# A change to a kernel

A Trainium2 kernel in raw Bass. Each change is traced through the code before it is run; then its result is given, and at the end why.

## The inputs

From the reference program:

~~~python
D_MODEL = 1024
BATCH = 1
SEQ = 512
DEPTH = 2
DEC_BATCH = 8
DEC_SEQ = 1
PAST_LEN = 1024
PAGE_SIZE = 128
HEAD_DIM = 64
ROT_DIM = HEAD_DIM // 4
ROPE_THETA = 500000.0
NSA_HEADS = 8
NSA_GROUPS = 2
NSA_HPG = NSA_HEADS // NSA_GROUPS
CMP_STRIDE = 16
CMP_BLOCK = 2 * CMP_STRIDE
SEL_BLOCK = 64
TOP_N = 16
WINDOW = 512
SB_HEADS = 4
FOX_HEADS = 4
FORGET_BIAS_INIT = 3.0
Q_BLOCK = 128
NSA_W = NSA_HEADS * HEAD_DIM
NSA_KV_W = NSA_GROUPS * HEAD_DIM
SB_W = SB_HEADS * HEAD_DIM
FOX_W = FOX_HEADS * HEAD_DIM
N_IN = NSA_W + 6 * NSA_KV_W + 3 * NSA_HEADS + 3 * SB_W + 3 * FOX_W + FOX_HEADS + 3 * D_MODEL
D_FF = ((8 * D_MODEL + 3 * 256 - 1) // (3 * 256)) * 256
SEL_FORCE_SCORE = 1.0e4
NEG_INF = -1.0e30
RMS_EPS = 1e-6
kernel_name = 'nsa_stickbreak_fox_hybrid_step'
~~~

The reference program's inputs, by name, type and shape:

~~~text
x_prompt: float32 [1, 512, 1024]
x_sample: float32 [8, 1, 1024]
cache_nsa_cmp_kv: float32 [2, 80, 128, 2, 2, 64]
cache_nsa_sel_kv: float32 [2, 80, 128, 2, 2, 64]
cache_sb_kv: float32 [2, 80, 128, 2, 4, 64]
cache_fox_kv: float32 [2, 80, 128, 2, 4, 64]
cache_fox_logf: float32 [2, 80, 128, 4]
state_nsa_win_kv: float32 [2, 8, 512, 2, 2, 64]
page_table: int32 [8, 8]
norm_mix_g: float32 [2, 1024]
norm_ffn_g: float32 [2, 1024]
norm_final_g: float32 [1024]
w_in: float32 [2, 1024, 5916]
b_forget: float32 [2, 4]
cmp_pos: float32 [2, 32, 64]
w_cmp_k: float32 [2, 2048, 64]
w_cmp_v: float32 [2, 2048, 64]
w_up_nsa: float32 [2, 512, 1024]
w_up_sb: float32 [2, 256, 1024]
w_up_fox: float32 [2, 256, 1024]
w_out: float32 [2, 1024, 1024]
w_ffn_gate: float32 [2, 1024, 2816]
w_ffn_up: float32 [2, 1024, 2816]
w_ffn_down: float32 [2, 2816, 1024]
~~~

## The kernel

This version passes the check below. Parts that the changes do not touch are left out, as marked.

~~~python
import concourse.bass as bass
from concourse import mybir
from contextlib import ExitStack
import numpy as np
P = 128
D = 1024
KD = D // P
SEQ, NS = 512, 8
T = SEQ + NS
H2 = T // 2
TT = SEQ // P
DEPTH = 2
PAST, PAGE = 1024, 128
NPG = PAST // PAGE
# ... lines 15 to 22 left out
DFF = 2816
NF = DFF // P
# ... lines 25 to 29 left out
NT = 22
# ... lines 31 to 34 left out
NATV = (SELV, WINV, SBV, SBV + 1, FXV, FXV + 1)
# ... lines 36 to 45 left out
CHUNKS = ([("in", c) for c in range(6)] + [("cmp", 0)]
# ... lines 47 to 49 left out
RING = 3
# ... lines 51 to 57 left out
USLOTS = 6
# ... lines 59 to 66 left out
_fx = TURNS.index((("fxk", 0, 0), 0))
# ... lines 68 to 71 left out
BEHIND = CHUNKS.index(("mg", 0, 0))
CMPT = 4 * NS
def in_order():
    dec = [("sc", 0), ("sc", 1), ("sc", 2)]
    last = {u[0]: n for n, (u, j) in enumerate(TURNS) if u[0][0] != "p"}
# ... lines 77 to 100 left out
    cutoff = parts.index(("turn", 41, 0))
# ... lines 102 to 116 left out
def w_dmas(ch):
    return {"cmp": 2, "up": 4, "ffn": 2}.get(ch[0], {("in", 0): 8, ("in", 2): 2}.get(ch, 1))
def u_dmas(u):
    return {"cmp": 4, "selk": 8, "selv": 8, "wink": 1, "winv": 1}.get(u[0], 4)
def layer_counts():
    items = len(ITEMS)
    ksteps = CMPT + len(TURNS)
    c = dict(sq_ready=2 * KD, sq_used=2 * KD, rs_ready=2, h_ready=2 * KD, x_upd=2 * KD,
# ... lines 125 to 128 left out
             kt_ps=ksteps, kt_ev=ksteps, kt_ea=CMPT, cs_ps=16, cs_ev=8, cvs_ps=2, cvs_ev=2,
             s_ps=items, nm_ready=items, exp_done=items, rr_ready=items, p_scaled=items, pt_ps=2 * items,
             pt_ev_a=items, pt_ev_d=items, pv_done=2 * len(SOFT), o_ev=8,
             sbz_ps=4, sb_ln=4, sb_sp=4, sbc_ps=4, sb_w=4, sb_pv=4,
             smm=sum(KSTEPS[u[0]] for u in UNITS[:NKU] if u[0] in ("selk", "wink", "fxk", "sbk")),
             sc_ps=1, sc_nm=1, sc_exp=1, sc_p=1, pg_ps=1, drop=1, snew=3, s_ev=4, s_nm=3, s_exp=3, s_p=3,
# ... lines 135 to 141 stand in the diff
    ALU, ACT, AX = mybir.AluOpType, mybir.ActivationFunctionType, mybir.AxisListType
    PER = layer_counts()
    ctx = ExitStack()
    with ctx:
        def sb(name, shape, dt=f32):
            return ctx.enter_context(nc.sbuf_tensor(name, shape, dt))
        xT = sb("xT", [P, KD, T])
        hT = sb("hT", [P, KD, T])
        PT = sb("PT", [P, NT, T])
        ring = sb("ring", [P, RING, 4096])
        ARENA = 6500
        arena = sb("arena", [P, ARENA])
        units = sb("units", [P, USLOTS, 1024])
        vnat = sb("vnat", [P, len(NATV), TT, P])
# ... lines 156 to 190 left out
        ps = ctx.enter_context(nc.psum_tensor("ps", [P, 8, 512], f32))
        def ar(at, *shape):
            n = int(np.prod(shape))
            v = arena[:, at:at + n]
            if len(shape) == 1:
                return v
            names = "abcd"[:len(shape)]
            return v.rearrange(f"p ({' '.join(names)}) -> p {' '.join(names)}", **dict(zip(names, shape)))
        posn = ar(5120, DEPTH, P)[0:STRIDE]
        sq, rs, rinv = ar(0, 2, T), ar(2 * T, T), ar(3 * T, T)
        ropet, knat, natS = ar(0, T), ar(T, len(NATV) + 2, TT * P), ar(T + 7 * 512 + 512, len(NAT), P)
        KC = arena[:, 0:4 * 8 * 162].rearrange("p (v g m n) -> p v g m n", v=2, g=G, m=8)
        W_OWN, W_POS = 2 * PAST // STRIDE, (2 * PAST + SEQ) // STRIDE
        cvT = ar(5184, 2, NCS)
        WC = [ring[:, 0, 1024 * j:1024 * (j + 1)].rearrange("p (m e) -> p m e", m=STRIDE) for j in range(2)]
        PTb = ring[:, 0, :].rearrange("p (a b c) -> p a b c", a=2, b=TT)
        Pb = ring[:, 2, 0:2048].rearrange("p (a b c) -> p a b c", a=2, b=2)
        zt, spb, wb = (ring[:, 0, i * 1280:(i + 1) * 1280] for i in range(3))
        SS, PTs, SW, PTw = ar(0, 1025), ar(1028, NPG, 64), ar(1544, 513), ar(2060, 4, 64)
        SF, PTf = ar(2320, 1025), ar(3348, NPG, 32)
        za, zsp, zw = ar(3604, 256), ar(3860, 256), ar(4116, NPG, 32)
        acc = ar(0, 256)
        ZS = arena[64:96, 0:1024]
        LFP = ar(4880, 512)[0:NS * NPG]
        KT = ar(5396, 2, 512)
        sg = [vnat[:, :, :, :].rearrange("p a b c -> p (a b c)")[:, i * T:(i + 1) * T] for i in range(2)]
        dg = ar(4372, 3, 64)[0:64]
        DM, pcT, t17 = ar(4564, 160)[0:NS], ar(4724, 64)[0:64], ar(4788, 4, 20)[0:64]
        UP = ar(0, 12, T)
        FT = ar(0, 7, H2)
# ... lines 221 to 226 stand in the diff
            a, n = CONST[name]
            return cst[0:rows, a:a + n]
        identb, mcausal, mstrict, mcmpb = (maskb[:, i * P:(i + 1) * P] for i in range(4))
        ident, rot = C("ident"), C("rot")
        o0 = CONST["upper"][0]
        cum_fwd = cst[:, o0:o0 + 4 * P]
        o1 = CONST["ones"][0]
        cum_bwd = cst[:, o1:o1 + 8 * P]
        sems = {}
        for name in list(PER) + ["const_in", "const_ok", "xt_ps", "xt_in", "y_ps", "y_ev", "y_dma", "win_dma", "pg_in",
                                 "post_ps", "dve_chain", "act_chain", "init_z"] \
# ... lines 238 to 244 stand in the diff
            if "layer" not in regs.setdefault(eng.engine, {}):
                regs[eng.engine].update(layer=eng.alloc_register("layer"), value=eng.alloc_register("wait_value"))
            eng.reg_mov(regs[eng.engine]["layer"], l)
            return Layer(0)
        def count(eng, l, per, n):
# ... lines 250 to 255 left out
        def at(eng, name, l, n):
            assert n >= 1, name
            return count(eng, l, PER[name], n + CREDIT.get(name, 0) + BASE.get(name, 0))
        def apart(eng):
            value = regs[eng.engine]["value"]
            eng.reg_add(value, value, 1)
            eng.reg_mul(value, value, 2)
        chunk_read, up, mg, ou = {}, 0, 0, 0
        for n, ch in enumerate(CHUNKS):
            k = ch[0]
            chunk_read[n] = {"in": lambda: ("proj_ps", (4, 8, None, 14, 18, 22)[ch[1]]), "cmp": lambda: ("cs_ps", 16),
# ... lines 267 to 273 stand in the diff
            cnt[n % RING] += 16 * w_dmas(ch)
            w_at.append(cnt[n % RING])
        w_per = cnt
        u_at, cnt, last_in = [], [0] * USLOTS, {}
        for n, u in enumerate(UNITS):
            cnt[n % USLOTS] += 16 * u_dmas(u)
# ... lines 280 to 290 left out
        def weights_in(eng, l, ch):
            n = CHUNKS.index(ch)
            eng.wait_ge(sems[f"w{n % RING}"], count(eng, l, w_per[n % RING], w_at[n]))
            return ring[:, n % RING, :]
        def unit_in(eng, l, u):
            n = UNITS.index(u)
            eng.wait_ge(sems[f"u{n % USLOTS}"], count(eng, l, u_per[n % USLOTS], u_at[n]))
            return units[:, n % USLOTS, :]
        def half(ap):
            return ap.rearrange("p (h t) -> p h t", h=2)
        def pair(b):
            return ps[:, b:b + 2, 0:H2]
        block = ctx.enter_context(nc.Block())
        @block.sync
        def _(sp):
            dma = sp.dma_start
            dma(cst[:, :], A["consts"][:, 0:NKEEP]).then_inc(sems["const_in"], 16)
            dma(hT[:, :, :].rearrange("p a b -> p (a b)")[:, 0:NCONST - NKEEP], A["consts"][:, NKEEP:NCONST]).then_inc(sems["const_in"], 16)
            dma(ar(0, TT, D), A["x_prompt"][0].rearrange("(t p) d -> p t d", p=P)).then_inc(sems["const_in"], 16)
            dma(ar(TT * D, D)[0:NS], A["x_sample"].rearrange("b s d -> (b s) d")).then_inc(sems["const_in"], 16)
# ... lines 311 to 319 left out
            def load_chunk(l, n):
                ch = CHUNKS[n]
                m = (n - RING) % NCH
                if n in (BEHIND, BEHIND + 1):
                    sp.wait_ge(sems["sb_pv"], at(sp, "sb_pv", Layer(0), 4))
                sp.wait_ge(sems[chunk_read[m][0]], at(sp, chunk_read[m][0], Layer(0 if n >= RING else -1), chunk_read[m][1]))
                slot, sem = ring[:, n % RING, :], sems[f"w{n % RING}"]
# ... lines 327 to 329 left out
                if ch == ("in", 0):
# ... lines 331 to 334 left out
                elif ch == ("in", 2):
# ... lines 336 to 338 left out
                elif ch[0] == "in":
                    c0 = (0, 512, 1024, 1304, 1816, 2328)[ch[1]]
# ... lines 341 to 367 left out
            def load_unit(l, n):
# ... lines 369 to 371 left out
                slot, sem = units[:, n % USLOTS, :], sems[f"u{n % USLOTS}"]
# ... lines 373 to 375 left out
                def pages_known(first, n):
                    for k in range(first // 2, (first + n) // 2):
                        if k not in held:
                            held.add(k)
# ... lines 380 to 389 left out
                if kind == "fxk" and h == 1:
                    first = page(b * NPG)
                    if b == 0:
                        sp.wait_ge(sems["cvs_ps"], at(sp, "cvs_ps", Layer(0), 2))
                    for i in range(b * NPG, (b + 1) * NPG):
                        pg = page(i) if i > b * NPG else first
# ... lines 396 to 401 left out
                else:
# ... lines 403 to 408 left out
                    first = page(b * NPG + h * k)
                    free()
                    for j in range(k):
                        pg = page(b * NPG + h * k + j) if j else first
# ... lines 413 to 417 left out
            with sp.Fori(0, DEPTH) as l:
# ... lines 419 to 421 left out
                for n in range(RING + 3):
# ... lines 423 to 425 left out
                for n in range(RING + 3, BEHIND):
# ... lines 427 to 429 left out
                for n in range(BEHIND, NCH):
                    load_chunk(l, n)
            sp.wait_ge(sems["win_dma"], 16 * DEPTH)
        @block.tensor
        def _(pe):
# ... lines 435 to 442 stand in the diff
                if k >= 2:
                    pe.wait_ge(sems["x_upd"], k - 1)
                for t in range(TT):
                    tp(ps[:, 2 * (k % 2), t * P:(t + 1) * P], ar(0, TT, D)[:, t, k * P:(k + 1) * P], P)
                tp(ps[:, 2 * (k % 2) + 1, 0:NS], ar(TT * D, D)[0:NS, k * P:(k + 1) * P], NS).then_inc(sems["xt_ps"], 1)
# ... lines 448 to 450 left out
            def norm(l, w):
                pe.wait_ge(sems["x_upd"], count(pe, l, PER["x_upd"], w * KD + KD - 2))
                for k in range(KD):
                    pe.wait_ge(sems["sq_ready"], at(pe, "sq_ready", l, w * KD + k + 1))
                    mm(ps[:, 0, 0:H2], C("ones")[:, 0:P], sq[:, k % 2, 0:H2], start=k == 0, stop=k == KD - 1)
                    mm(ps[:, 1, 0:H2], C("ones")[:, 0:P], sq[:, k % 2, H2:T], start=k == 0, stop=k == KD - 1).then_inc(sems["sq_used"], 1)
            def tile(b, pairs, before=lambda k: None):
                n = len(pairs)
                for k, (w, a) in enumerate(pairs):
                    before(k)
                    mm(ps[:, b, 0:H2], w, a[:, 0:H2], start=k == 0, stop=k == n - 1)
                    last = mm(ps[:, b + 1, 0:H2], w, a[:, H2:T], start=k == 0, stop=k == n - 1)
                return last
            def project(l):
                def post(i):
                    pe.wait_ge(sems["proj_ev"], at(pe, "proj_ev", l, i + 1))
                    if i in ROPE:
                        r = ROPE.index(i)
# ... lines 469 to 472 left out
                        mm(ps[:, 4, 0:H2], rot, PT[:, i, 0:H2], start=True, stop=True)
                        mm(ps[:, 5, 0:H2], rot, PT[:, i, H2:T], start=True, stop=True).then_inc(sems["rot_ps"], 1)
                def nat(i):
                    if i not in NAT:
                        return
                    n = NAT.index(i)
                    if i in ROPE:
                        pe.wait_ge(sems["rope_done"], at(pe, "rope_done", l, ROPE.index(i) + 1))
                    if n >= 2:
                        pe.wait_ge(sems["nat_ev"], at(pe, "nat_ev", l, n - 1))
                    for t in range(TT):
                        last = tp(ps[:, 6 + n % 2, t * P:(t + 1) * P], PT[:, i, t * P:(t + 1) * P], P)
                    last.then_inc(sems["nat_ps"], 1)
                for i in range(NT):
                    c = i // 4 if i < 8 else 2 if i < 10 else 3 + (i - 10) // 4
                    w = weights_in(pe, l, ("in", c)).rearrange("p (k n) -> p k n", k=KD)
# ... lines 489 to 491 left out
                    for k in range(KD):
                        if i == 0:
                            pe.wait_ge(sems["h_ready"], at(pe, "h_ready", l, k + 1))
                        mm(ps[:, 2 * (i % 2), 0:H2], w[:, k, j * P:(j + 1) * P], hT[:, k, 0:H2], start=k == 0, stop=k == KD - 1)
                        last = mm(ps[:, 2 * (i % 2) + 1, 0:H2], w[:, k, j * P:(j + 1) * P], hT[:, k, H2:T], start=k == 0, stop=k == KD - 1)
                    last.then_inc(sems["proj_ps"], 1)
                    if i == WINV:
                        pe.wait_ge(sems["rope_done"], at(pe, "rope_done", l, ROPE.index(WINK)))
                        for t in range(TT):
                            for k in range(KD):
                                mm(ps[:, 5, 264 + 28 * t:292 + 28 * t], hT[:, k, t * P:(t + 1) * P], w[:, k, 256:284], start=k == 0, stop=k == KD - 1)
                        for k in range(KD):
                            last = mm(ps[0:NS, 4, 264:292], hT[:, k, SEQ:T], w[:, k, 256:284], start=k == 0, stop=k == KD - 1)
# ... lines 505 to 676 left out
            def turn_s(l, n):
                u, j = TURNS[n]
                if u[0] == "lf":
                    pe.wait_ge(sems["lf_in"], at(pe, "lf_in", l, PER["lf_in"]))
# ... lines 681 to 688 left out
                bank = ps[:, 4, :]
# ... lines 690 to 771 left out
            def value_s(l, b, h):
# ... lines 773 to 787 left out
                bank = ps[:, 4 + 3 * (b % 2), :]
# ... lines 789 to 796 left out
                fox.then_inc(sems["v_fox"], 1)
                stick.then_inc(sems["v_sb"], 1)
                sel.then_inc(sems["v_sel"], 1)
# ... lines 800 to 818 left out
            def merge(l):
# ... lines 820 to 822 left out
                for hf in range(2):
                    w = weights_in(pe, l, ("up", hf))
                    for br in range(3):
                        k0 = (0, 4, 6)[br]
                        for c in range(4):
                            if n >= 4:
                                pe.wait_ge(sems["mt_ev"], at(pe, "mt_ev", l, n - 3))
                            tile(2 * (n % 4), [(w[:, (k0 + k) * 512 + c * P:(k0 + k) * 512 + (c + 1) * P], PT[:, t, :]) for k, t in enumerate(OT[br])]
                                 ).then_inc(sems["mt_ps"], 1)
                            n += 1
                    for br in range(3):
                        w = weights_in(pe, l, ("mg", hf, br)).rearrange("p (k n) -> p k n", k=KD)
                        for c in range(4):
                            pe.wait_ge(sems["mt_ev"], at(pe, "mt_ev", l, n - 3))
                            tile(2 * (n % 4), [(w[:, k, c * P:(c + 1) * P], hT[:, k, :]) for k in range(KD)]).then_inc(sems["mt_ps"], 1)
                            n += 1
                for hf in range(2):
                    w = weights_in(pe, l, ("out", hf)).rearrange("p (k n) -> p k n", k=KD)
                    for c in range(4):
                        if n < 52:
                            pe.wait_ge(sems["mt_ev"], at(pe, "mt_ev", l, n - 3))
                        else:
                            pe.wait_ge(sems["x_upd"], at(pe, "x_upd", l, n - 51))
                        if hf == 0 and c == 0:
                            pe.wait_ge(sems["u_ready"], at(pe, "u_ready", l, 8))
                        tile(2 * (n % 4), [(w[:, k, c * P:(c + 1) * P], PT[:, UT[k], :]) for k in range(KD)]).then_inc(sems["mt_ps"], 1)
                        n += 1
            def ffn(l):
                def product(bank, w, a, first=False):
                    for k in range(KD // 2):
                        last = mm(ps[:, bank, 0:H2], w[:, k, :], a[:, k, :], start=first and k == 0, stop=True, skip_group_check=True)
                    return last
                lo, hi = slice(0, P), slice(P, 2 * P)
                for j in range(NF // 2):
                    w = weights_in(pe, l, ("ffn", j)).rearrange("p (q k n) -> p q k n", q=2, k=KD)
                    w1, w2, ws = w[:, :, 0:KD // 2], w[:, :, KD // 2:KD], [WS[(2 * j + q) % 3] for q in range(2)]
# ... lines 859 to 863 left out
                    for q in range(2):
                        if j:
                            if q == 0:
                                ready("silu", 4 * (j - 1) + 3)
                            else:
                                ready("hid", 4 * (j - 1) + 3)
                        else:
                            pe.wait_ge(sems["h_ready"], at(pe, "h_ready", l, KD + KD // 2))
                        product(3 * q, w1[:, q, :, lo], quarter(0), True).then_inc(sems["f_1"], 1)
                    for q in range(2):
                        if j:
                            ready("d_11", 2 * (j - 1) + q + 1)
                        else:
                            pe.wait_ge(sems["h_ready"], at(pe, "h_ready", l, 2 * KD))
                        product(3 * q + 1, w2[:, q, :, lo], quarter(2), True).then_inc(sems["f_11"], 1)
                    for q in range(2):
                        ready("t_sum", 1)
                        summed(q, 1)
                        ready("d_12", 2 * (j - 1) + q + 1)
                        product(3 * q + 2, ws[q][:, 0], BT[:, 0], True)
                    for q in range(2):
                        ready("t_sum", 2)
                        summed(q, 3)
                        ready("c_1", 2 * j + q + 1)
                        product(3 * q, ws[q][:, 2], BT[:, 1]).then_inc(sems["f_u"], 1)
                    for q in range(2):
                        ready("t_sum", 3)
                        ready("c_u", 2 * j + q + 1)
                        product(3 * q, ws[q][:, 1], BT[:, 2]).then_inc(sems["f_22"], 1)
                    for q in range(2):
                        ready("t_sum", 4)
                        ready("c_3", 2 * j + q + 1)
                        product(3 * q, w2[:, q, :, hi], BT[:, 3]).then_inc(sems["f_21"], 1)
                    for q in range(2):
# ... lines 898 to 915 stand in the diff
                project(l)
                compress(l)
                attend(l)
                merge(l)
                norm(l, 1)
                ffn(l)
            norm(DEPTH, 0)
            for k in range(KD):
# ... lines 924 to 926 left out
                for t in range(TT):
                    tp(ps[:, 4 + 2 * (k % 2), t * P:(t + 1) * P], hT[:, k, t * P:(t + 1) * P], P)
                tp(ps[0:NS, 5 + 2 * (k % 2), 0:P], hT[:, k, SEQ:T], P).then_inc(sems["y_ps"], 1)
        @block.scalar
        def _(act):
# ... lines 932 to 934 left out
            def norm(l, w):
                for k in range(KD):
                    act.wait_ge(sems["x_upd"], at(act, "x_upd", l, k + 1)) if w else act.wait_ge(sems["x_upd"], count(act, l, PER["x_upd"], k + 1))
                    if k >= 2:
                        act.wait_ge(sems["sq_used"], at(act, "sq_used", l, w * KD + k - 1))
                    fn(sq[:, k % 2, :], xT[:, k, :], ACT.Square).then_inc(sems["sq_ready"], 1)
                act.wait_ge(sems["sq_used"], at(act, "sq_used", l, (w + 1) * KD))
                fn(half(rs), pair(0), ACT.Sqrt, bias=epsb[:, 0:1], scale=1.0 / D).then_inc(sems["rs_ready"], 1)
            def project(l):
# ... lines 944 to 947 left out
                def store(n):
                    t = NAT[n]
                    act.wait_ge(sems["nat_ev"], at(act, "nat_ev", l, n + 1))
                    src = vnat[:, NATV.index(t), :, :] if t in NATV else rows(knat[:, NATK.index(t), :])
# ... lines 952 to 972 left out
                for i in range(NT):
                    act.wait_ge(sems["proj_ps"], at(act, "proj_ps", l, i + 1))
                    fn(half(PT[:, i, :]), pair(2 * (i % 2)), ACT.Copy, scale=SCALE if i in QTILES else 1.0).then_inc(sems["proj_ev"], 1)
# ... lines 976 to 994 left out
                act.wait_ge(sems["out_dma"], at(act, "out_dma", l, PER["out_dma"]))
                act.sem_inc(sems["new_ready"], 1)
# ... lines 997 to 1041 left out
            def values(l, u):
                idx, br = SOFT[u]
                if br in ("win", "fox"):
                    act.wait_ge(sems["pv_done"], at(act, "pv_done", l, 2 * u + 2))
                    fn(PT[:, idx if idx < 4 else FXQ + idx - 4, 0:SEQ], ps[:, 3, :], ACT.Copy).then_inc(sems["o_ev"], 1)
# ... lines 1047 to 1061 left out
            def stick_v(l, hd):
                if hd % 2:
                    act.wait_ge(sems["sb_pv"], at(act, "sb_pv", l, hd + 1))
                    fn(PT[:, SBQ + hd // 2, 0:SEQ], ps[:, 3, :], ACT.Copy).then_inc(sems["o_ev"], 1)
# ... lines 1066 to 1086 left out
            def merge(l):
                for n in range(48):
                    act.wait_ge(sems["mt_ps"], at(act, "mt_ps", l, n + 1))
                    hf, m = n // 24, n % 24
                    if m < 12:
                        if n >= 24:
                            act.wait_ge(sems["u_ready"], at(act, "u_ready", l, 4))
                        fn(half(UP[:, m, :]), pair(2 * (n % 4)), ACT.Copy).then_inc(sems["mt_ev"], 1)
                    else:
# ... lines 1096 to 1098 left out
                        fn(half(sg[k % 2]), pair(2 * (n % 4)), ACT.Sigmoid).then_inc(sems["mt_ev"], 1)
            def ffn(l):
                def copies(name, j, made, m):
                    for q in range(2):
                        act.wait_ge(sems[name], at(act, name, l, 2 * j + q + 1))
                        fn(FT[:, (m, (4, 5, None, 6)[m])[q]], ps[:, 3 * q, 0:H2], ACT.Copy).then_inc(sems[made], 1)
                def silu(name, j, m):
                    act.wait_ge(sems[name], at(act, name, l, 2 * j + 1))
                    fn(FT[:, m], ps[:, 0, 0:H2] if name == "f_21" else FT[:, m], ACT.Silu).then_inc(sems["silu"], 1)
                for j in range(NF // 2):
                    if j:
                        act.wait_ge(sems["hid"], at(act, "hid", l, 4 * j))
                    copies("f_1", j, "c_1", 0)
                    copies("f_u", j, "c_u", 1)
                    silu("d_11", j, 0)
                    copies("f_22", j, "c_3", 3)
                    silu("d_22", j, 3)
                    silu("f_21", j, 2)
                    silu("d_12", j, 1)
# ... lines 1118 to 1130 left out
            act.dma_start(out["y_prompt"][0].rearrange("(t p) d -> p t d", p=P), PT[:, 0:8, :].rearrange("p a b -> p (a b)")[:, 0:4096]
                          .rearrange("p (t d) -> p t d", t=TT)).then_inc(sems["y_dma"], 16)
            act.dma_start(out["y_sample"].rearrange("b s d -> (b s) d"), PT[0:NS, 8:10, :].rearrange("p a b -> p (a b)")[:, 0:D]).then_inc(sems["y_dma"], 16)
            act.wait_ge(sems["y_dma"], 32)
            act.wait_ge(sems["out_dma"], DEPTH * PER["out_dma"])
        @block.gpsimd
        def _(pool):
            with pool.Fori(0, DEPTH) as i0:
                l = in_layers(pool, i0)
                for n, (u, i) in enumerate(ITEMS):
# ... lines 1141 to 1144 left out
                    apart(pool)
                    for hh in range(2):
# ... lines 1147 to 1149 left out
                        else:
                            c = (idx + 4 * hh) * 3 + ("cmp", "sel", "win").index(br)
                            last = nc.gpsimd.tensor_scalar(p, p, one, gnat[:, i, c:c + 1], ALU.mult, ALU.mult)
                    last.then_inc(sems["p_scaled"], 1)
                tt = nc.gpsimd.tensor_tensor
                lo, hi = slice(0, P), slice(P, 2 * P)
                for j in range(NF // 2):
                    w = weights_in(pool, l, ("ffn", j)).rearrange("p (q k n) -> p q k n", q=2, k=KD)
                    for q in range(2):
                        g = 2 * j + q
                        a11, a12, a21, a22 = (w[:, q, 0:4, lo], w[:, q, 4:8, lo], w[:, q, 0:4, hi], w[:, q, 4:8, hi])
                        s1, s3, s2, s4 = (WS[g % 3][:, i] for i in range(4))
                        if g >= 3:
                            pool.wait_ge(sems["f_12"], at(pool, "f_12", l, g - 2))
                        apart(pool)
                        tt(s1, a21, a22, ALU.add).then_inc(sems["w_sum"], 1)
                        tt(s3, a11, a21, ALU.subtract).then_inc(sems["w_sum"], 1)
                        pool.wait_ge(sems["w_sum"], at(pool, "w_sum", l, 4 * g + 1))
                        apart(pool)
                        tt(s2, s1, a11, ALU.subtract).then_inc(sems["w_sum"], 1)
# ... lines 1170 to 1175 stand in the diff
            chain, layer = [0], [0]
            def link(ins):
                chain[0] += 1
                ins.then_inc(sems["dve_chain"], 1)
                dve.wait_ge(sems["dve_chain"], count(dve, layer[0], DVE_CHAIN, chain[0]))
            def own(ins, name, l, n):
                ins.then_inc(sems[name], 1)
                dve.wait_ge(sems[name], at(dve, name, l, n))
# ... lines 1184 to 1186 left out
            last = v.tensor_copy(maskb[:, P:4 * P], hT[:, :, :].rearrange("p a b -> p (a b)")[:, 0:3 * P])
# ... lines 1188 to 1192 left out
            for k in range(KD):
                dve.wait_ge(sems["xt_ps"], k + 1)
                v.tensor_copy(xT[:, k, 0:SEQ], ps[:, 2 * (k % 2), :])
                v.tensor_copy(xT[:, k, SEQ:T], ps[:, 2 * (k % 2) + 1, 0:NS]).then_inc(sems["x_upd"], 1)
# ... lines 1197 to 1199 left out
            def norm(l, w, g):
# ... lines 1201 to 1204 left out
                for k in range(KD):
                    v.scalar_tensor_tensor(hT[:, k, :], xT[:, k, :], g(k), rinv, ALU.mult, ALU.mult).then_inc(sems["h_ready"], 1)
            def project(l):
                def rope(i):
                    r = ROPE.index(i)
                    dve.wait_ge(sems["proj_ev"], at(dve, "proj_ev", l, i + 1))
                    dve.wait_ge(sems["rot_ps"], at(dve, "rot_ps", l, r + 1))
                    v.tensor_tensor(half(ropet), pair(4), half(C("sin")), ALU.mult)
                    link(v.tensor_tensor(PT[:, i, :], PT[:, i, :], C("cos"), ALU.mult))
                    v.tensor_tensor(PT[:, i, :], PT[:, i, :], ropet, ALU.add).then_inc(sems["rope_done"], 1)
                def nat(i):
                    n = NAT.index(i)
                    dve.wait_ge(sems["nat_ps"], at(dve, "nat_ps", l, n + 1))
                    dst = vnat[:, NATV.index(i), :, :].rearrange("p t c -> p (t c)") if i in NATV else knat[:, NATK.index(i), :]
                    v.tensor_copy(dst, ps[:, 6 + n % 2, :]).then_inc(sems["nat_ev"], 1)
                for i in range(NT + 2):
                    if i == WINK:
# ... lines 1222 to 1225 left out
                        v.tensor_tensor(lfn[:, :, :], gnat[:, :, 24:28], b.rearrange("p (a h) -> p a h", a=1).broadcast_to([P, TT, 4]), ALU.add)
                        v.tensor_tensor(lfs[:, :], gsmp[:, 24:28], b[0:NS, :], ALU.add).then_inc(sems["gate_ev"], 1)
# ... lines 1228 to 1237 left out
                for i, t in enumerate(NATV):
                    v.tensor_copy(vnew[:, i, :], natS[0:NS, NAT.index(t), :])
                dve.wait_ge(sems["gate_ev"], at(dve, "gate_ev", l, 1))
                dve.wait_ge(sems["lf_ln"], at(dve, "lf_ln", l, 1))
                v.scalar_tensor_tensor(lfn[:, :, :], lfn[:, :, :], 0.0, lft[:, :, :], ALU.min, ALU.subtract)
                v.scalar_tensor_tensor(lfs[:, :], lfs[:, :], 0.0, lfst[:, :], ALU.min, ALU.subtract).then_inc(sems["lf_done"], 1)
# ... lines 1244 to 1319 left out
            def stick(l, hd):
# ... lines 1321 to 1323 left out
                v.scalar_tensor_tensor(spb, zp, 0.0, zt, ALU.max, ALU.add).then_inc(sems["sb_sp"], 1)
# ... lines 1325 to 1347 left out
            def turn_s(l, n):
                u, j = TURNS[n]
                dve.wait_ge(sems["kt_ps"], at(dve, "kt_ps", l, CMPT + n + 1))
                bank = ps[:, 4, :]
# ... lines 1352 to 1357 left out
                elif u[0] == "p_sel":
                    v.tensor_copy(PTs[:, :, :].rearrange("p j c -> p (j c)"), bank).then_inc(sems["kt_ev"], 1)
                elif u[0] == "p_win":
                    v.tensor_copy(PTw[:, :, :].rearrange("p j c -> p (j c)"), bank[:, 0:256]).then_inc(sems["kt_ev"], 1)
                elif u[0] == "p_fox":
                    v.tensor_copy(PTf[:, :, :].rearrange("p j c -> p (j c)"), bank[:, 0:256]).then_inc(sems["kt_ev"], 1)
                elif u[0] == "p_new":
                    v.tensor_copy(DM[:, :], ps[0:NS, 4, 0:160]).then_inc(sems["kt_ev"], 1)
                else:
# ... lines 1367 to 1369 left out
                    v.tensor_copy(KT[:, m % 2, :], bank).then_inc(sems["kt_ev"], 1)
# ... lines 1371 to 1394 left out
            def zs(l, part):
# ... lines 1396 to 1400 left out
                elif part == 3:
                    dve.wait_ge(sems["zc_ps"], at(dve, "zc_ps", l, 1))
                    link(v.tensor_copy(za, ps[:, 5, 0:256]))
                    v.tensor_tensor(za, za, ps[:, 7, 0:256], ALU.add).then_inc(sems["z_sum"], 1)
            def value_s(l, b, h):
                if not h:
                    return
                for name in ("v_sel", "v_fox", "v_sb"):
# ... lines 1409 to 1411 left out
                for rows, w in ((slice(0, 64), P), (slice(64, 128), 256)):
# ... lines 1413 to 1415 left out
                    else:
                        last = v.scalar_tensor_tensor(acc[rows, 0:w], o, mine, acc[rows, 0:w], ALU.mult, ALU.add)
                own(last, "acc_up", l, b + 1)
            def attend(l):
# ... lines 1420 to 1424 left out
                for g in range(G):
                    r = slice(g * DH, (g + 1) * DH)
                    for t in range(4):
                        v.tensor_copy(PT[r, t, SEQ:T], ps[r, 6, g * 4 + t:g * 4 + t + 57:8])
                    for f in range(2):
                        v.tensor_copy(PT[r, FXQ + f, SEQ:T], ps[r, 6, 64 + f * 16 + g:64 + f * 16 + g + 15:2])
                        last = v.tensor_copy(PT[r, SBQ + f, SEQ:T], ps[r, 6, 96 + f * 16 + g:96 + f * 16 + g + 15:2])
                last.then_inc(sems["so_ev"], 1)
            def merge(l):
                for k in range(24):
                    hf, br, c = k // 12, k % 12 // 4, k % 4
                    dve.wait_ge(sems["mt_ev"], at(dve, "mt_ev", l, 24 * hf + 12 + k % 12 + 1))
                    u = PT[:, UT[4 * hf + c], :]
# ... lines 1438 to 1440 left out
                    own(v.tensor_tensor(UP[:, 4 * br + c, :], sg[k % 2], UP[:, 4 * br + c, :], ALU.mult), "mul", l, k + 1)
                    if br == 1:
                        link(v.tensor_tensor(u, u, UP[:, 4 * br + c, :], ALU.add))
                    else:
                        v.tensor_tensor(u, u, UP[:, 4 * br + c, :], ALU.add).then_inc(sems["u_ready"], 1)
                for n in range(8):
                    dve.wait_ge(sems["mt_ps"], at(dve, "mt_ps", l, 48 + n + 1))
                    v.tensor_tensor(half(xT[:, n, :]), half(xT[:, n, :]), pair(2 * (n % 4)), ALU.add).then_inc(sems["x_upd"], 1)
            def ffn(l):
                dve.wait_ge(sems["h_ready"], at(dve, "h_ready", l, 2 * KD))
                own(v.tensor_tensor(BT[:, 0], quarter(1), quarter(0), ALU.subtract), "t_sum", l, 1)
                v.tensor_tensor(BT[:, 1], quarter(3), BT[:, 0], ALU.subtract).then_inc(sems["t_sum"], 1)
                own(v.tensor_tensor(BT[:, 2], quarter(3), quarter(1), ALU.subtract), "t_sum", l, 3)
                v.tensor_tensor(BT[:, 3], quarter(2), BT[:, 1], ALU.subtract).then_inc(sems["t_sum"], 1)
                for j in range(NF // 2):
                    a, b, d = ([ps[:, 3 * q + i, 0:H2] for q in range(2)] for i in range(3))
                    c11, c12, c22 = ((FT[:, i], FT[:, i2]) for i, i2 in ((0, 4), (1, 5), (3, 6)))
                    def mult(m, other, name):
                        i = (0, 3, 2, 1).index(m)
                        dve.wait_ge(sems["silu"], at(dve, "silu", l, 4 * j + i + 1))
                        dve.wait_ge(sems[name], at(dve, name, l, 2 * j + 2))
                        v.tensor_tensor(PT[:, 2 * j + m // 2, m % 2 * H2:(m % 2 + 1) * H2], FT[:, m], other, ALU.mult).then_inc(sems["hid"], 1)
                    for q in range(2):
                        dve.wait_ge(sems["f_11"], at(dve, "f_11", l, 2 * j + q + 1))
                        dve.wait_ge(sems["c_1"], at(dve, "c_1", l, 2 * j + q + 1))
                        v.tensor_tensor(c11[q], c11[q], b[q], ALU.add).then_inc(sems["d_11"], 1)
                    for q in range(2):
                        dve.wait_ge(sems["c_3"], at(dve, "c_3", l, 2 * j + q + 1))
                        v.tensor_tensor(c22[q], c22[q], d[q], ALU.add).then_inc(sems["d_22"], 1)
                    mult(0, c11[1], "d_11")
                    mult(3, c22[1], "d_22")
                    mult(2, a[1], "f_21")
                    for q in range(2):
# ... lines 1474 to 1483 stand in the diff
                v.tensor_copy(posL[:, :], posT[:, bass.ds(i, 1), :].rearrange("p a c -> p (a c)"))
                link(v.tensor_copy(bfl[:, :], bfb[:, bass.ds(i, 1), :].rearrange("p a c -> p (a c)")))
                norm(l, 0, lambda k: gl[:, 0, k:k + 1])
                project(l)
                compress(l)
# ... lines 1489 to 1496 left out
            yp = PT[:, 0:8, :].rearrange("p a b -> p (a b)")[:, 0:4096].rearrange("p (t d) -> p t d", t=TT)
            ysm = PT[0:NS, 8:10, :].rearrange("p a b -> p (a b)")[:, 0:D]
# ... lines 1499 to 1563 left out
~~~

## The check

Each version is built for the chip and then run in the instruction-level simulator with its race detector on. The run must end, and the outputs must be finite and agree with the reference within bounds. A version can fail by a data race, a semaphore race, a deadlock, NaN or inf, wrong values, a read of memory that it has not written, or a refusal by the build. The simulator fills memory that was never written with NaN and refuses most reads of bytes that still belong to an earlier tile.

## Change 1, to the kernel above

~~~diff
--- before.py
+++ after.py
@@ -135,7 +135,8 @@
              zt_ps=1, z_abs=1, z_sp=1, zc_ps=1, z_w=1, z_sum=1, dg=3,
              v_sel=2 * NS, v_fox=2 * NS, v_sb=2 * NS, acc_up=NS, so_ps=1, so_ev=1,
              mt_ps=56, mt_ev=48, mul=24, u_ready=8, t_sum=4, w_sum=4 * NF,
-             f_1=NF, f_11=NF, f_u=NF, f_22=NF, f_21=NF, f_12=NF, c_1=NF, c_u=NF, c_3=NF, d_11=NF, d_22=NF, d_12=NF, silu=2 * NF, hid=2 * NF, down_ps=8)
+             f_1=NF, f_11=NF, f_u=NF, f_22=NF, f_21=NF, f_12=NF, c_1=NF, c_u=NF, c_3=NF, d_11=NF, d_22=NF, d_12=NF, silu=2 * NF, hid=2 * NF,
+             t_down=9, dw_sum=16, p_1=4, p_2=4, p_6=4, p_3=4, p_7=4, p_4=4, r_1=4, r_2=4, r_u=4, r_3=4, r_7=4, r_d=4)
     return c
 def build(nc, A, out):
     f32, bf16, i32 = mybir.dt.float32, mybir.dt.bfloat16, mybir.dt.int32
@@ -221,6 +222,12 @@
         BT = ar(2080, 4, KD // 2, H2)
         WS = [units[:, :, :].rearrange("p a b -> p (a b)")[:, 2048 * i:2048 * (i + 1)].rearrange("p (s k n) -> p s k n", s=4, k=KD // 2)
               for i in range(3)]
+        NK = NF // 2
+        DT = [v.rearrange("p (k t) -> p k t", k=NK) for v in
+              (vnat[:, :, :, :].rearrange("p a b c -> p (a b c)")[:, 0:NK * H2], hT[:, :, :].rearrange("p a b -> p (a b)")[:, 0:NK * H2], ar(0, NK * H2))]
+        DS = [units[:, :, :].rearrange("p a b -> p (a b)")[:, 1408 * i:1408 * (i + 1)].rearrange("p (k n) -> p k n", k=NK) for i in range(4)]
+        def hidden(l):
+            return PT[:, NK * (l // 2):NK * (l // 2) + NK, l % 2 * H2:(l % 2 + 1) * H2]
         def quarter(l):
             return hT[:, 4 * (l // 2):4 * (l // 2) + 4, l % 2 * H2:(l % 2 + 1) * H2]
         def C(name, rows=P):
@@ -238,7 +245,7 @@
                 + [f"w{i}" for i in range(RING)] + [f"u{i}" for i in range(USLOTS)]:
             sems[name] = ctx.enter_context(nc.semaphore(name))
         VALUE_SEM = {"selv": "v_sel", "winv": "v_sel", "fxv": "v_fox", "sbv": "v_sb"}
-        CREDIT = {name: PER[name] for name in ("down_ps", "v_sel", "v_fox", "v_sb")}
+        CREDIT = {name: PER[name] for name in ("p_6", "p_4", "v_sel", "v_fox", "v_sb")}
         BASE = {"x_upd": KD}
         regs = {}
         def in_layers(eng, l):
@@ -267,7 +274,7 @@
                              "up": lambda: ("mt_ps", 24 * ch[1] + 12),
                              "mg": lambda: ("mt_ps", 24 * ch[1] + 12 + 4 * (ch[2] + 1)),
                              "out": lambda: ("mt_ps", 48 + 4 * (ch[1] + 1)), "ffn": lambda: ("f_12", 2 * (ch[1] + 1)),
-                             "down": lambda: ("down_ps", 2 * ch[1] + ch[2] + 1)}[k]()
+                             "down": lambda: (("p_6", "p_4")[ch[2]], ch[1] + 1)}[k]()
         chunk_read[2] = ("gate_ps", 1)
         w_at, cnt = [], [0] * RING
         for n, ch in enumerate(CHUNKS):
@@ -435,8 +442,7 @@
             mm = nc.tensor.matmul
             def tp(o, i, n):
                 return nc.tensor.transpose(o, i, ident[0:n, 0:n])
-            pe.sem_inc(sems["down_ps"], PER["down_ps"])
-            for name in ("v_sel", "v_fox", "v_sb"):
+            for name in ("p_6", "p_4", "v_sel", "v_fox", "v_sb"):
                 pe.sem_inc(sems[name], PER[name])
             pe.wait_ge(sems["const_in"], 16 * 11)
             for k in range(KD):
@@ -898,18 +904,44 @@
                         summed(q, 4)
                         ready("d_22", 2 * j + q + 1)
                         product(3 * q + 2, ws[q][:, 3], quarter(3)).then_inc(sems["f_12"], 1)
-                pe.wait_ge(sems["hid"], at(pe, "hid", l, 2 * NF))
+                a, b, d, e, f = 6, 7, 2, 3, 4
+                def long(bank, w, x, first=True):
+                    for k in range(NK):
+                        last = mm(ps[:, bank, 0:H2], w[:, k, :], x[:, k, :], start=first and k == 0, stop=True, skip_group_check=True)
+                    return last
                 for n in range(4):
-                    if n >= 2:
-                        pe.wait_ge(sems["x_upd"], at(pe, "x_upd", l, KD + 2 * (n - 1)))
-                    for h in range(2):
-                        w = weights_in(pe, l, ("down", n, h))[:, 0:NF // 2 * 256].rearrange("p (k n) -> p k n", k=NF // 2)
-                        for k in range(NF // 2):
-                            for c in range(2):
-                                for t in range(2):
-                                    last = mm(ps[:, 4 * (n % 2) + 2 * c + t, 0:H2], w[:, k, c * P:(c + 1) * P], PT[:, h * (NF // 2) + k, t * H2:(t + 1) * H2],
-                                              start=h == 0 and k == 0, stop=h == 1 and k == NF // 2 - 1)
-                        last.then_inc(sems["down_ps"], 1)
+                    def got(name, m):
+                        if m >= 1:
+                            pe.wait_ge(sems[name], at(pe, name, l, m))
+                    w1, w2 = (weights_in(pe, l, ("down", n, h))[:, 0:NK * 256].rearrange("p (k n) -> p k n", k=NK) if not h else
+                              ring[:, CHUNKS.index(("down", n, h)) % RING, 0:NK * 256].rearrange("p (k n) -> p k n", k=NK) for h in range(2))
+                    got("r_7", n)
+                    if n == 0:
+                        pe.wait_ge(sems["hid"], at(pe, "hid", l, 4 * (NK // 2 + 1)))
+                    long(a, w1[:, :, lo], hidden(0)).then_inc(sems["p_1"], 1)
+                    weights_in(pe, l, ("down", n, 1))
+                    got("r_2", n)
+                    if n == 0:
+                        pe.wait_ge(sems["hid"], at(pe, "hid", l, 2 * NF))
+                    long(b, w2[:, :, lo], hidden(2)).then_inc(sems["p_2"], 1)
+                    got("t_down", 6)
+                    got("dw_sum", 4 * n + 1)
+                    got("r_d", n)
+                    long(d, DS[0], DT[0])
+                    got("t_down", 7)
+                    got("dw_sum", 4 * n + 3)
+                    got("r_1", n + 1)
+                    long(a, DS[2], DT[1], False).then_inc(sems["p_6"], 1)
+                    got("dw_sum", 4 * n + 4)
+                    got("r_3", n)
+                    long(e, DS[3], hidden(3)).then_inc(sems["p_3"], 1)
+                    got("t_down", 8)
+                    got("r_u", n + 1)
+                    long(a, DS[1], hidden(1), False).then_inc(sems["p_7"], 1)
+                    got("t_down", 9)
+                    if n:
+                        pe.wait_ge(sems["x_upd"], at(pe, "x_upd", l, KD + 2 * n))
+                    long(f, w2[:, :, hi], DT[2]).then_inc(sems["p_4"], 1)
             with pe.Fori(0, DEPTH) as i:
                 l = in_layers(pe, i)
                 norm(l, 0)
@@ -1170,6 +1202,22 @@
                         pool.wait_ge(sems["w_sum"], at(pool, "w_sum", l, 4 * g + 3))
                         apart(pool)
                         tt(s4, a12, s2, ALU.subtract).then_inc(sems["w_sum"], 1)
+                for n in range(4):
+                    w1, w2 = (weights_in(pool, l, ("down", n, h))[:, 0:NK * 256].rearrange("p (k n) -> p k n", k=NK) for h in range(2))
+                    a11, a12, a21, a22 = w1[:, :, lo], w2[:, :, lo], w1[:, :, hi], w2[:, :, hi]
+                    if n == 0:
+                        pool.wait_ge(sems["f_12"], at(pool, "f_12", l, NF))
+                    else:
+                        pool.wait_ge(sems["p_7"], at(pool, "p_7", l, n))
+                    apart(pool)
+                    tt(DS[0], a21, a22, ALU.add).then_inc(sems["dw_sum"], 1)
+                    tt(DS[1], a11, a21, ALU.subtract).then_inc(sems["dw_sum"], 1)
+                    pool.wait_ge(sems["dw_sum"], at(pool, "dw_sum", l, 4 * n + 1))
+                    apart(pool)
+                    tt(DS[2], DS[0], a11, ALU.subtract).then_inc(sems["dw_sum"], 1)
+                    pool.wait_ge(sems["dw_sum"], at(pool, "dw_sum", l, 4 * n + 3))
+                    apart(pool)
+                    tt(DS[3], a12, DS[2], ALU.subtract).then_inc(sems["dw_sum"], 1)
         @block.vector
         def _(dve):
             v = nc.vector
@@ -1474,10 +1522,35 @@
                         dve.wait_ge(sems["f_12"], at(dve, "f_12", l, 2 * j + q + 1))
                         v.tensor_tensor(c12[q], c12[q], d[q], ALU.add).then_inc(sems["d_12"], 1)
                     mult(1, c12[1], "d_12")
+                    if j <= NK // 2:
+                        dve.wait_ge(sems["hid"], at(dve, "hid", l, 4 * (j + 1)))
+                        k = slice(2 * j, min(2 * j + 2, NK))
+                        v.tensor_tensor(DT[0][:, k], hidden(1)[:, k], hidden(0)[:, k], ALU.subtract).then_inc(sems["t_down"], 1)
+                dve.wait_ge(sems["hid"], at(dve, "hid", l, 2 * NF))
+                dve.wait_ge(sems["t_down"], at(dve, "t_down", l, 6))
+                v.tensor_tensor(DT[1], hidden(3), DT[0], ALU.subtract).then_inc(sems["t_down"], 1)
+                own(v.tensor_tensor(hidden(1), hidden(3), hidden(1), ALU.subtract), "t_down", l, 8)
+                v.tensor_tensor(DT[2], hidden(2), DT[1], ALU.subtract).then_inc(sems["t_down"], 1)
+                a, b, d, e, f = (ps[:, i, 0:H2] for i in (6, 7, 2, 3, 4))
                 for n in range(4):
-                    dve.wait_ge(sems["down_ps"], at(dve, "down_ps", l, 2 * n + 2))
-                    for c in range(2):
-                        v.tensor_tensor(half(xT[:, 2 * n + c, :]), half(xT[:, 2 * n + c, :]), pair(4 * (n % 2) + 2 * c), ALU.add).then_inc(sems["x_upd"], 1)
+                    x11, x12, x21, x22 = (xT[:, 2 * n + c, t * H2:(t + 1) * H2] for c in range(2) for t in range(2))
+                    def add(x, bank):
+                        return v.tensor_tensor(x, x, bank, ALU.add)
+                    dve.wait_ge(sems["p_1"], at(dve, "p_1", l, n + 1))
+                    own(add(x11, a), "r_1", l, n + 1)
+                    dve.wait_ge(sems["p_2"], at(dve, "p_2", l, n + 1))
+                    add(x11, b).then_inc(sems["r_2"], 1)
+                    dve.wait_ge(sems["p_6"], at(dve, "p_6", l, n + 1))
+                    own(add(x12, a), "r_u", l, n + 1)
+                    dve.wait_ge(sems["p_3"], at(dve, "p_3", l, n + 1))
+                    own(add(x12, e), "r_3", l, n + 1)
+                    add(x12, d).then_inc(sems["x_upd"], 1)
+                    dve.wait_ge(sems["p_7"], at(dve, "p_7", l, n + 1))
+                    add(x22, a)
+                    own(add(x21, a), "r_7", l, n + 1)
+                    add(x22, d).then_inc(sems["r_d"], 1)
+                    dve.wait_ge(sems["p_4"], at(dve, "p_4", l, n + 1))
+                    add(x21, f).then_inc(sems["x_upd"], 1)
             with dve.Fori(0, DEPTH) as i:
                 l = layer[0] = in_layers(dve, i)
                 v.tensor_copy(gl[:, :, :], gam[:, bass.ds(2 * i, 2), :])
~~~

### Trace

1. The hunks, in order.
 - `layer_counts`: drops `down_ps`; adds `t_down=9, dw_sum=16`, six `p_*` and six `r_*` counts of 4.
 - Buffers: `DT[0]` in `vnat`, `DT[1]` in `hT`, `DT[2]=ar(0, NK*H2)`, four `DS` of 1408 floats in `units`, and `hidden(l)` as quarters of `PT`.
 - `CREDIT`, the `pe.sem_inc` loop and `chunk_read["down"]`: `p_6` and `p_4` replace `down_ps`.
 - PE: seven products into banks 6, 7, 2, 3, 4.
 - Pool: four sums per n.
 - DVE: the `DT` sums, and banks added into `xT`.

2. Is the algebra right? S1=a21+a22, S3=a11-a21, S2=S1-a11, S4=a12-S2. With h0..h3 as the blocks of the hidden matrix, T1=h1-h0, T2=h3-T1, T3=h3-h1, and `DT[2]`=h2-T2. Bank 6 holds P1, then P1+S2·T2, then that plus S3·T3. The result x11 gets P1+P2. x12 gets U2+P3+P5, x22 gets U3+P5, and x21 gets U3 plus a22·(h2-T2). These are the Winograd forms with the sign of T4 folded in, so the numbers agree.

3. Do the counts close? NK=11, and `if j <= NK // 2` runs for j=0..5, giving 6 increments of `t_down`; the slices are 0:2 up to 10:11. Then come 7, 8 and 9. At j, `mult` has written tiles 2j and 2j+1, and `hid` at 4(j+1) covers them. `hid` at 24 covers tiles 0..11 for P1; 44 covers the rest. `dw_sum` is 4 per n, 16 in all. Each `p_*` and `r_*` is 4.

4. Credit: can the first chunk loads hang? With Layer(-1) and a credit of 4, `at` asks for n, at most 4, and `pe.sem_inc(sems[name], PER[name])` gives 4. Chunk (n,0) is freed by `p_6`, which PE issues after `got("dw_sum", 4 * n + 3)`, so Pool's reads of a11 and a21 are over. Chunk (n,1) is freed by `p_4`, after `got("dw_sum", 4 * n + 4)`. Both releases cover Pool.

5. PSUM. Bank 6 is rewritten after `r_1`, then `r_u`, then for the next n after `r_7`; the x22 read of bank 6 stands before the `r_7` add on DVE's FIFO. Bank 7 waits for `r_2`, bank 2 for `r_d`, bank 3 for `r_3`, and bank 4 for `x_upd` at KD+2n, which is where x21 of n-1 ends. At n=0 `hid` at 44 follows the last reads of banks 2, 3 and 4 in `ffn`. No two engines meet in a bank. The flags suit the case: the Trainium skill's PSUM page says `first_mm` clears the bits over a bank, and each of these banks holds one group.

6. DVE on its own results. x11 waits through `own(..., "r_1")`; x12 through `r_u` and `r_3`; x21 and x22 through `r_7`. `DT[1]` waits for `t_down` 6, and the `own` at 8 covers `DT[1]` before `DT[2]` reads it. Closed by waits on completion semaphores rather than by queue order.

7. Cycle check, n=0. P1 leads to `r_1`; S2·T2 needs `r_1`; `r_u` needs `p_6`; `p_3` is issued before the wait on `r_u`, and DVE takes `p_3` after `r_u`; `p_7` follows. Pool's n=1 needs `p_7` at 1. The order has no circle. At n=3 the same sequence ends with `p_4` at 4.

8. Who else uses the bytes of `DT`? `DT[0]`: 2860 of 3072 floats of `vnat`. `sg` lies there and is read by DVE in `merge` with `own(..., "mul")`; the next layer's `nat` copies wait on `nat_ps`, later on PE than all reads of `DT[0]`. `DT[1]`: 2860 of 4160 floats of `hT`. The last quarter read precedes `f_12`, and the next `hT` write by DVE comes after its own waits on `p_6`.

9. `DT[2]` is `ar(0, 2860)`. On entry, `FT` (0..1820) and `BT` (from 2080) are dead: DVE has waited for `silu` and for `f_12`. On exit, `sq = ar(0, 2, T)` occupies arena floats 0..1039, inside `DT[2]`. Which wait holds ACT's next `norm` back from it?
 For w=0, ACT runs `act.wait_ge(sems["x_upd"], count(act, l, PER["x_upd"], k + 1))` and then `fn(sq[:, k % 2, :], xT[:, k, :], ACT.Square)`. The `sq_used` wait stands under `if k >= 2`, so k=0 has only the first one.
 `x_upd` values: 8 from the input load, 9..16 from layer 0's `merge`, 17..24 from its down projection (PER is 16, BASE is 8). For the second layer, k=0 waits for 17.

10. When is 17 reached? In the new DVE loop at n=0 it is `add(x12, d).then_inc(sems["x_upd"], 1)`, after `p_3`. PE then still has `p_7` and `long(f, w2[:, :, hi], DT[2])` for n=0, and the same read of `DT[2]` at n=1, 2 and 3. ACT at 17 writes `sq[:, 0]`, arena floats 0..519, which are `DT[2]` columns k=0 and most of k=1 (260 floats each, both whole). At 18, after x21 of n=0, it writes floats 520..1039, the columns k=2 and 3, while n=1..3 are still to be read.
 Does PE's side order it? PE waits for `x_upd` at KD+2n and for the `r_*`; none waits for, or is waited on by, `sq_ready` before the next `norm`. ACT takes no part in the down projection. In the earlier version this early start was harmless: the removed matmuls read `PT` and `ring` only.

11. Could an unseen line close it? ACT's loop is among lines 1118 to 1130, left out and not in the diff; the printed names that mark the end of the `DT[2]` reads (`p_4`) are new, and no unchanged line can name them. A wait there for all 24 of `x_upd` would, but the printed per-k wait would then be idle. After the last layer the final norm has the same exposure if it uses the same function.

12. Remaining places. `DS` lies in `units`; Pool's n=0 waits for `f_12` at NF, and later ones for `p_7`. The guard on the next layer's unit loads is in left-out lines. The Pool operands are in SBUF, which is legal; each product writes 260 floats, within a bank. `vnat`, `hT` and arena views fit.

13. Weighing: algebra, counts, PSUM and credits hold. The one fault seen is the write of `sq[:, 0]` and `sq[:, 1]` by ScalarE against TensorE's reads of `DT[2]`, with no semaphore between them. It is met at the end of the first layer, and the race detector should report it before the spoiled x21 is compared. The forecast is a data race.

Verdict before the run: it fails with a data race (chance of passing: 6 in 100).

### Result

The version failed with a data race.

~~~text
RaceCondition: Single-core race (core 0)
WRITE(arena) without proper synchronization with prior op READ(arena) which is PE instruction #3696, but this WRITE is only synchronized with PE instructions through #3684.
Prior Instruction I-13994 :  PE Matmult wait:S[t_down]>=R[PE_wait_value] out=[dt.float32@ps_set+2048:[[4096, 128], [1, 260]]] in=[dt.float32@arena_set:[[6500, 128], [1, 260]], dt.float32@ring_set+8320:[[12288, 128], [1, 128]]] start_tensor_calc=True stop_tensor_calc=True tile_size=(128, 128) tile_position=(0, 0) 
Current Instruction I-14474 : ACT Activation wait:S[x_upd]>=R[Activation_wait_value] out=[dt.float32@arena_set:[[6500, 128], [1, 520]]] in=[dt.float32@xT_set:[[4160, 128], [1, 520]], 0, 1, 0] func=ActivationFunctionType.Square  update:S[sq_ready]++1
~~~

## Trying a fix

Step 10 found it. Prior I-13994 is `long(f, w2[:, :, hi], DT[2])`: `ps_set+2048` is bank 4, arena columns 0..259. Current I-14474 is `Square` into `sq[:, 0]`, columns 0..519, behind `x_upd` only. ScalarE must first wait for the fourth `p_4` of that layer.

~~~diff
--- before.py
+++ after.py
@@ -966,4 +966,6 @@
             act.wait_ge(sems["init_z"], 2)
             def norm(l, w):
+                if not w:
+                    act.wait_ge(sems["p_4"], count(act, l, PER["p_4"], PER["p_4"]))
                 for k in range(KD):
                     act.wait_ge(sems["x_upd"], at(act, "x_upd", l, k + 1)) if w else act.wait_ge(sems["x_upd"], count(act, l, PER["x_upd"], k + 1))
~~~

The wait asks for 4, 8 and 12: the credit alone, then four `p_4` per finished layer. The last one follows every read of `DT[2]`, and no `p_4` needs the next norm, so no circle arises. `rs` and `rinv` follow through `sq_used`. The remaining risk is the left-out guard of the unit loads over `DS`; it is likely that SP has passed a `p_4` wait for a chunk by then. Chance of passing: 82 in 100.

The patched version passed the check.

The run confirms that the `p_4` wait removes the race; the patched version was not run on a chip. It cures the fault: ScalarE starts no `Square` over `DT[2]` until TensorE's last read. It gives up starting the next `norm` during the down projection. The values 4, 8 and 12 rest on the left-out body of `count`, that 12 is ever asked for on ScalarE's left-out final `norm` call, and "`rinv` follow through `sq_used`" on left-out DVE lines. No other printed place needs mending.

## Why change 1 failed

The rule, from the message and the code: a write needs a semaphore path from every earlier read of the same bytes on another engine. A count that marks a tile of `xT` as finished is no such path for the scratch that later products still read.

The fault is not only the checker's: the Trainium skill's architecture page calls unsynchronised access to the same memory a real hazard.

The trace in hindsight. The verdict's forecast of a data race was right. Steps 9 and 10 decided it.

Step 10 has one false phrase, "most of k=1": 520 floats are exactly two columns of 260, so k=1 is whole, as its own parenthesis says. Step 9 is off by one for `FT`: its 7·260 floats are 0..1819, not 0..1820, which changes nothing. Step 11's "no unchanged line can name them" holds only for a name written out: the unchanged wait in `load_chunk` reaches `p_4` through `chunk_read`, though on SP and not on ScalarE.

The patched version settles for the checker that `DT[0]`, `DT[1]`, the credits, the banks and the `DS` sums hold, with `DT[2]` left where the change put it. Steps 4, 11 and 12 leaned on left-out lines (`count`, ACT's loop, the unit-load guard). The failing run stopped at its first race, so the final norm's exposure in step 11 was not shown by itself; the patch covers it if that norm uses the same function.

To carry over. When a change adds a scratch view of a shared arena, find which other engine next writes those bytes and which increment starts it: here a per-tile `x_upd` count let the next `norm` begin while later products still read the scratch.
